# A change to a kernel

A Trainium2 kernel in Tile. Each change is traced through the code before it is run; then its result is given, and at the end why.

## The inputs

From the reference program:

~~~python
D_MODEL = 1024
BATCH = 1
SEQ = 256
DEPTH = 2
MLA_HEADS = 8
MLA_NOPE = 64
MLA_ROPE = 32
MLA_QK = MLA_NOPE + MLA_ROPE
MLA_V = 64
Q_LORA = 384
KV_LORA = 256
ROPE_THETA = 10000.0
Q_BLOCK = 128
MLA_WIDTH = MLA_HEADS * MLA_V
HG_HEADS = 4
HG_DK = 128
HG_DV = 128
HG_CHUNK = 32
HG_KW = HG_HEADS * HG_DK
HG_WIDTH = HG_HEADS * HG_DV
D_FF = -(-8 * D_MODEL // (3 * 256)) * 256
NORM_EPS = 1e-6
IN_SPLITS = (Q_LORA, KV_LORA, MLA_ROPE, HG_KW, HG_KW, HG_WIDTH, HG_WIDTH, D_MODEL, D_MODEL)
D_IN = sum(IN_SPLITS)
HEAD_DIM = 64
N_ATTN_HEADS = 8
N_KV_HEADS = 2
GQA_GROUP = N_ATTN_HEADS // N_KV_HEADS
ATTN_WIDTH = N_ATTN_HEADS * HEAD_DIM
KV_WIDTH = N_KV_HEADS * HEAD_DIM
ROPE_DIM = HEAD_DIM // 4
ROPE_THETA_2 = 500000.0
DILATED_PATTERNS = ((128, 1), (512, 4), (2048, 16))
ATTN_BLOCK = 128
SSM_HEAD_DIM = 64
SSM_HEADS = 16
SSM_INNER = SSM_HEADS * SSM_HEAD_DIM
SSM_GROUPS = 2
D_STATE = 128
CONV_WIDTH = 4
CHUNK = 128
CONV_CH = SSM_INNER + 2 * SSM_GROUPS * D_STATE
def setup_inputs(seed=0):
    out = dict(first_inputs(seed))
    for name, value in second_inputs(seed + 1).items():
        if name != "x":
            out[name + "_2"] = value
    return out
def setup_inputs(seed=0):
    import zlib
    import numpy as np
    out = dict(_drawn_inputs(seed))
    spreads = {}
    factors = {'mla_norm_cq': 8.0,
     'mla_norm_ckv': 8.0,
     'mla_q_norm': 8.0,
     'mla_k_norm': 8.0,
     'hg_out_norm': 3.833,
     'conv_b_2': 5.426,
     'ssm_norm_2': 14.013,
     'norm_ffn_2': 3.865,
     'final_norm_2': 8.146}
    for name, (base, spread) in spreads.items():
        noise = np.random.default_rng([zlib.crc32(name.encode()), seed]).standard_normal(out[name].shape)
        drawn = base * np.exp(spread * noise) if base else spread * noise
        out[name] = __import__('jax').numpy.asarray(drawn.astype(out[name].dtype))
    for name, factor in factors.items():
        out[name] = (out[name] * factor).astype(out[name].dtype)
    return out
~~~

## The kernel

This version passes the check below. Parts that the changes do not touch are left out, as marked.

~~~python
import math
from contextlib import ExitStack
import numpy as np
import concourse.bass as bass
import concourse.tile as tile
from concourse import mybir
from concourse._compat import with_exitstack
F32 = mybir.dt.float32
F32R = mybir.dt.float32r
I32 = mybir.dt.int32
U8 = mybir.dt.uint8
AF = mybir.ActivationFunctionType
ALU = mybir.AluOpType
AX = mybir.AxisListType
D = 1024
T = 256
P = 128
NC = D // P
DFF = 2816
NF = DFF // P
L = 2
NH = 8
EPS1 = 1e-6
EPS2 = 1e-5
RSQRT_SEED = 1597463007.0
NEG = -2.0 ** 99
QPERM = [0, 4, 1, 5, 2, 6, 3, 7]
LEVELS = (1, 2, 4, 8, 16)
def _cdiv(a, b):
    return -(-a // b)
def _unit(w, k0, kn, cols):
    blk = w[k0 * P:(k0 + kn) * P][:, cols]
    return np.ascontiguousarray(blk.reshape(kn, P, -1).transpose(1, 0, 2)).reshape(-1)
# ... lines 34 to 79 left out
def _plan_ffn(suffix, last):
# ... lines 81 to 84 left out
    if not last:
        for m in range(8):
            for k0 in (0, 11):
                u.append(("w_down" + suffix, k0, 11, r(128 * m, 128 * m + 128)))
    else:
        for h in range(2):
            for k0 in range(0, NF, 4):
                u.append(("w_down" + suffix, k0, min(4, NF - k0), r(512 * h, 512 * h + 512)))
    return u
def _plans():
    out = []
    for l in range(L):
        out.append((f"wa{l}", l, _plan_a()))
        out.append((f"fa{l}", l, _plan_ffn("", False)))
    for l in range(L):
        out.append((f"wb{l}", l, _plan_b()))
        out.append((f"fb{l}", l, _plan_ffn("_2", l == L - 1)))
    return out
def _usize(u):
    nm, k0, kn, cols = u
    return kn * len(cols) * (2 if isinstance(nm, tuple) else 1)
def _fm_cols():
    c, at = {}, 0
    def add(name, n):
        nonlocal at
        c[name] = (at, n)
        at += n
# ... lines 112 to 125 left out
    c, at = {}, 0
    def add(name, n):
        nonlocal at
        c[name] = (at, n)
        at += n
# ... lines 131 to 139 left out
def _const_cols():
    c, at = {}, 0
    def add(name, n):
        nonlocal at
        c[name] = (at, n)
        at += n
    add("ident", 128)
    add("triu", 128)
    add("ropec", 64)
    add("ropes", 64)
    add("invf", 8)
    return c, at
# ... lines 152 to 154 left out
    def put(name, v):
        o, w = cols[name]
        a[:, o:o + w] = np.asarray(v).reshape(P, w)
# ... lines 158 to 167 left out
    add = np.where(cnt > 0, np.log(np.maximum(cnt, 1).astype(np.float64)), NEG)
# ... lines 169 to 204 left out
    def put(name, v):
        o, w = cols[name]
        a[:, o:o + w] = v
    def fm(v):
        return v.reshape(-1, P).T
# ... lines 210 to 224 left out
    def swap(v):
        return np.concatenate([v[80:96], v[64:80]])
# ... lines 227 to 240 left out
def hybrid_stack_kernel(ctx: ExitStack, tc: tile.TileContext, A: dict, out: bass.AP,
                        stages=("a0", "a1", "b0", "b1"), final=True):
    nc = tc.nc
    V, S, G, PE = nc.vector, nc.scalar, nc.gpsimd, nc.tensor
    cp = ctx.enter_context(tc.tile_pool(name="cp", bufs=1))
    wp = ctx.enter_context(tc.tile_pool(name="wp", bufs=3))
    sp = ctx.enter_context(tc.tile_pool(name="sp", bufs=2))
    tp = ctx.enter_context(tc.tile_pool(name="tp", bufs=4))
    pm = ctx.enter_context(tc.tile_pool(name="pm", bufs=4, space=bass.MemoryType.PSUM))
    pq = ctx.enter_context(tc.tile_pool(name="pq", bufs=4, space=bass.MemoryType.PSUM))
    dp = ctx.enter_context(tc.tile_pool(name="dp", bufs=1, space=bass.MemoryType.DRAM))
    uid = [0]
    def nm(s):
        uid[0] += 1
        return f"{s}_{uid[0]}"
    def sb(tag, shape, dt=F32):
        return sp.tile(shape, dt, tag=tag, name=nm(tag), bufs=SLOTS[tag])
    def tiny(n, name="t"):
        return tp.tile([P, n], F32, tag=f"t{n}", name=nm(name), bufs=5 if n == 32 else 4 if n == 16 else 6)
    def psm():
        return pm.tile([P, 512], F32, tag="mm", name=nm("mm"))
    def psq(tag):
        return pq.tile([P, 512], F32, tag=tag, name=nm(tag), bufs=PSB[tag])
    WFB, WSB = 3, 6
    SLOTS = {"q": 4, "h": 4, "t": 4, "Z": 2, "Dm": 1, "sg": 1, "r": 8, "pr": 2, "PT": 2, "m": 2, "OF": 1, "hv": 2}
    PSB = {"at": 2, "rc": 2}
# ... lines 267 to 269 left out
    x = cp.tile([P, NC, T], F32, tag="x", name="x")
    pfm = cp.tile([P, nfm], F32, tag="pfm", name="pfm")
    prow = cp.tile([P, nrw], F32, tag="prow", name="prow")
    cst = cp.tile([P, ncs], F32, tag="cst", name="cst")
    hgm = cp.tile([P, len(LEVELS) + 1, P], U8, tag="hgm", name="hgm")
    pos_i = cp.tile([P, 2], I32, tag="pos", name="pos_i")
    ones = cp.tile([P, P], F32, tag="ones", name="ones")
# ... lines 277 to 284 left out
    G.tensor_copy(out=hgm, in_=hgi)
    nc.scalar.dma_start(out=pos_i, in_=A["pos"])
    V.memset(ones, 1.0)
    def fm(name, c=None):
        o, n = fmc[name]
        return pfm[:, o:o + n] if c is None else pfm[:, o + c:o + c + 1]
    def rw(name):
        o, n = rwc[name]
        return prow[:, o:o + n]
    def cs(name):
        o, n = csc[name]
        return cst[:, o:o + n]
    ident = cs("ident")
    triu = cs("triu")
    idr = cp.tile([P, P], F32R, tag="idr", name="idr")
    mskR = cp.tile([P, 896], F32R, tag="mskR", name="mskR")
    dilL = cp.tile([P, 384], F32R, tag="dilL", name="dilL")
    mst = sb("h", [P, 896])
    nc.scalar.dma_start(out=mst, in_=A["msk"])
    G.tensor_copy(out=idr, in_=ident)
    G.tensor_copy(out=mskR, in_=mst)
    G.tensor_tensor(out=dilL, in0=mst[:, 512:896], in1=mskR[:, 512:896].bitcast(F32), op=ALU.subtract)
    causR, caus1R, negR = mskR[:, 0:P], mskR[:, P:3 * P], mskR[:, 3 * P:4 * P]
    dil0R, dil1R = [mskR[:, 512:640], dilL[:, 0:P]], [mskR[:, 640:896], dilL[:, P:3 * P]]
    class Stream:
        def __init__(self, name, plan):
            self.ap, self.plan, self.i, self.off = A[name], plan, 0, 0
        def next(self):
            u = self.plan[self.i]
            n = _usize(u)
            kn = u[2]
            src = self.ap[self.off:self.off + P * n].rearrange("(p f) -> p f", p=P)
            per = n // kn
            res = []
            k = 0
            while k < kn:
                m = min(kn - k, 1024 // per)
                if kn - k - m == 1 and m > 1:
                    m = _cdiv(kn - k, 2)
                wf = wp.tile([P, 1024], F32, tag="wf", name=nm("wf"), bufs=WFB)
                wh = wp.tile([P, 1024], F32R, tag="wh", name=nm("wh"), bufs=WSB)
                wl = wp.tile([P, 1024], F32R, tag="wl", name=nm("wl"), bufs=WSB)
                c = m * per
                f = wf[:, :c]
                nc.sync.dma_start(out=f, in_=src[:, k * per:k * per + c])
                S.activation(wh[:, :c], f, AF.Copy)
                V.tensor_tensor(out=wl[:, :c], in0=f, in1=wh[:, :c].bitcast(F32), op=ALU.subtract)
                res.append((wh[:, :c].rearrange("p (k c) -> p k c", k=m),
                            wl[:, :c].rearrange("p (k c) -> p k c", k=m), m))
                k += m
            self.i += 1
            self.off += P * n
            return res
    streams = {n: Stream(n, p) for n, l, p in _plans()}
    def mm3(ps, sh, sl, mh, ml, start, stop):
        PE.matmul(ps, lhsT=sh, rhs=mh, start=start, stop=False)
        PE.matmul(ps, lhsT=sh, rhs=ml, start=False, stop=False)
        PE.matmul(ps, lhsT=sl, rhs=mh, start=False, stop=stop)
    def lin_fm(ps, units, c0, xh, xl):
        tot = sum(u[2] for u in units)
        k = 0
        for wh, wl, kn in units:
            for j in range(kn):
                mm3(ps, wh[:, j, c0:c0 + P], wl[:, j, c0:c0 + P], xh[k], xl[k], k == 0, k == tot - 1)
                k += 1
    def lin_tm(tiles, units, xh, xl, n, k0=0, first=True, last=True):
        tot = sum(u[2] for u in units)
        k = 0
        for wh, wl, kn in units:
            for j in range(kn):
                for t in range(2):
                    mm3(tiles[t], xh[k0 + k][:, t * P:t * P + P], xl[k0 + k][:, t * P:t * P + P],
                        wh[:, j, :n], wl[:, j, :n], first and k == 0, last and k == tot - 1)
                k += 1
    def rsqrt(src, n, scale, eps):
        v = tiny(n, "rv")
        y = tiny(n, "ry")
        a = tiny(n, "ra")
        V.tensor_scalar(out=v, in0=src, scalar1=scale, scalar2=eps, op0=ALU.mult, op1=ALU.add)
        V.tensor_scalar(out=y.bitcast(I32), in0=v.bitcast(I32), scalar1=-0.5, scalar2=RSQRT_SEED,
                        op0=ALU.mult, op1=ALU.add)
        for _ in range(3):
            V.tensor_tensor(out=a, in0=y, in1=y, op=ALU.mult)
            V.scalar_tensor_tensor(out=a, in0=a, scalar=-0.5, in1=v, op0=ALU.mult, op1=ALU.mult)
            V.scalar_tensor_tensor(out=y, in0=a, scalar=1.5, in1=y, op0=ALU.add, op1=ALU.mult)
        return y
    def split(dsth, dstl, src, scale=1.0):
        S.activation(dsth, src, AF.Copy if isinstance(scale, float) else AF.Identity, scale=scale)
        V.scalar_tensor_tensor(out=dstl, in0=src, scalar=scale, in1=dsth.bitcast(F32), op0=ALU.mult, op1=ALU.subtract)
    def norm_prep(gname, eps):
        xh = cp.tile([P, NC, T], F32R, tag="xh", name=nm("xh"))
        xl = cp.tile([P, NC, T], F32R, tag="xl", name=nm("xl"))
        for c in range(NC):
            split(xh[:, c], xl[:, c], x[:, c], fm(gname, c))
        ss = [psq("rc"), psq("rc")]
        for c in range(0, NC, 2):
            sq = sb("m", [P, 2, T])
# ... lines 382 to 390 left out
        dg = tp.tile([P, T], F32, tag="dg", name=nm("dg"), bufs=1)
        for t in range(2):
            V.tensor_scalar(out=dg[:, t * P:t * P + P], in0=ident, scalar1=r[:, t:t + 1], scalar2=None, op0=ALU.mult)
        pb = psq("rc")
        PE.matmul(pb[:, 0:T], lhsT=ones, rhs=dg, start=True, stop=True)
        rb = tp.tile([P, T], F32, tag="rb", name=nm("rb"), bufs=1)
        S.activation(rb, pb[:, 0:T], AF.Copy)
        return [xh[:, c] for c in range(NC)], [xl[:, c] for c in range(NC)], r, rb
    def rb2(rb):
        return rb.rearrange("p (o t) -> p o t", o=1).to_broadcast([P, 2, T])
    def transpose_split(src_of, nch, scale_of, ptags):
        hs, ls = [], []
        for c in range(0, nch, 2):
            ps = psq(ptags[c // 2 % len(ptags)]).rearrange("p (c t) -> p c t", c=2)
            m = min(2, nch - c)
            for j in range(m):
                for t in range(2):
                    PE.transpose(ps[:, j, t * P:t * P + P], src_of(c + j, t), ident)
            h = sb("r", [P, 2, T], F32R)
            l = sb("r", [P, 2, T], F32R)
            sc = [scale_of(c + j) for j in range(m)]
            if m == 2 and sc[0] is sc[1]:
                split(h, l, ps, sc[0])
            else:
                for j in range(m):
                    split(h[:, j], l[:, j], ps[:, j], sc[j])
            for j in range(m):
                hs.append(h[:, j])
                ls.append(l[:, j])
        return hs, ls
    def out_residual(st, hs, ls):
        for p in range(4):
            ps = psm().rearrange("p (m t) -> p m t", m=2)
            u = st.next()
            for m in range(2):
                lin_fm(ps[:, m], u, m * P, hs, ls)
            V.tensor_tensor(out=x[:, 2 * p:2 * p + 2], in0=x[:, 2 * p:2 * p + 2], in1=ps, op=ALU.add)
    def attention(units, qk, vs, maskR, out, kvh):
        for t, hs in units:
            n = t + 1
            nh = len(hs)
            ps = psq("at").rearrange("p (h k) -> p h k", h=nh)
            for i, m in enumerate(maskR[t]):
                PE.matmul(ps, lhsT=idr, rhs=m.rearrange("p (o k) -> p o k", o=1).to_broadcast([P, nh, n * P]),
                          start=i == 0, stop=False, skip_group_check=True)
            for h in range(nh):
                q, k = qk(hs[h], t)
                PE.matmul(ps[:, h], lhsT=q, rhs=k[:, 0:n * P], start=False, stop=True, skip_group_check=True)
            mx = tiny(nh, "mx")
            V.tensor_reduce(out=mx, in_=ps, axis=AX.X, op=ALU.max, negate=True)
            pr = sb("pr", [P, nh, n * P])
            for h in range(nh):
                S.activation(pr[:, h], ps[:, h], AF.Exp, bias=mx[:, h:h + 1])
            pt = psq("at").rearrange("p (h k) -> p h k", k=P)
            for i in range(4):
                PE.transpose(pt[:, i], pr.rearrange("p h (a k) -> p (h a) k", k=P)[:, i], ident)
            PT = sb("PT", [P, 4, P])
            S.activation(PT, pt, AF.Copy)
            po = psq("at")[:, 0:nh * 65].rearrange("p (h d) -> p h d", h=nh)
            for h in range(nh):
                for a in range(n):
                    PE.matmul(po[:, h], lhsT=PT[:, h * n + a], rhs=vs[a][:, kvh(hs[h])], start=a == 0, stop=a == n - 1)
            rs = tiny(nh, "rs")
            V.reciprocal(out=rs.rearrange("p (h o) -> p h o", o=1), in_=po[:, :, 64:65])
            step = hs[1] - hs[0]
            V.tensor_tensor(out=out[t][:, hs[0]:hs[-1] + 1:step], in0=po[:, :, 0:64],
                            in1=rs.rearrange("p (h o) -> p h o", o=1).to_broadcast([P, nh, 64]), op=ALU.mult)
    def hidden_slots():
        for tag in ("h", "t", "q"):
            for _ in range(4):
                s = sb(tag, [P, 2, 2, T], F32R)
                for j in range(2):
                    yield s[:, j]
    def ffn(st, gname, eps, last):
        xh, xl, r, rb = norm_prep(gname, eps)
        hh, hl = [], []
        slots = hidden_slots()
        for j in range(NF):
            u = st.next()
            ps = psm().rearrange("p (m t) -> p m t", m=2)
            for m in range(2):
# ... lines 472 to 477 left out
            if j % 2 == 0:
                h2, l2 = next(slots), next(slots)
            split(h2[:, j % 2], l2[:, j % 2], hid)
            hh.append(h2[:, j % 2])
            hl.append(l2[:, j % 2])
        if not last:
            for p in range(4):
                ps = psm().rearrange("p (m t) -> p m t", m=2)
                for m in range(2):
                    us = st.next() + st.next()
                    lin_fm(ps[:, m], us, 0, hh, hl)
                V.tensor_tensor(out=x[:, 2 * p:2 * p + 2], in0=x[:, 2 * p:2 * p + 2], in1=ps, op=ALU.add)
            return None
        pss = []
        for h in range(2):
# ... lines 493 to 495 left out
            for i in range(n):
                u = st.next()
                lin_tm(ps, u, hh, hl, 512, k0=k0, first=i == 0, last=i == n - 1)
                k0 += sum(v[2] for v in u)
# ... lines 500 to 506 left out
    def lower_bound():
        lbt = tp.tile([P, 9, 4], F32, tag="lbt", name="lbt", bufs=1)
        a0, a1 = fm("lb0"), fm("lb1")
        V.tensor_tensor(out=lbt[:, 0], in0=a0, in1=a1, op=ALU.max)
        V.tensor_tensor(out=lbt[:, 1], in0=a0, in1=lbt[:, 0], op=ALU.subtract)
        V.tensor_tensor(out=lbt[:, 2], in0=a1, in1=lbt[:, 0], op=ALU.subtract)
        S.activation(lbt[:, 1:3], lbt[:, 1:3], AF.Exp)
        V.tensor_tensor(out=lbt[:, 3], in0=lbt[:, 1], in1=lbt[:, 2], op=ALU.add)
        V.reciprocal(out=lbt[:, 3], in_=lbt[:, 3])
        V.tensor_tensor(out=lbt[:, 1], in0=lbt[:, 1], in1=lbt[:, 3], op=ALU.mult)
        V.tensor_tensor(out=lbt[:, 2], in0=lbt[:, 2], in1=lbt[:, 3], op=ALU.mult)
        V.tensor_tensor(out=lbt[:, 4], in0=lbt[:, 1], in1=lbt[:, 2], op=ALU.add)
        V.tensor_tensor(out=lbt[:, 4], in0=lbt[:, 4], in1=lbt[:, 1], op=ALU.subtract)
        V.tensor_scalar(out=lbt[:, 4], in0=lbt[:, 4], scalar1=0.0, scalar2=None, op0=ALU.max)
        V.tensor_scalar(out=lbt[:, 5], in0=lbt[:, 4], scalar1=-1.0, scalar2=1.0, op0=ALU.mult, op1=ALU.add)
        V.tensor_scalar(out=lbt[:, 6], in0=lbt[:, 5], scalar1=0.5, scalar2=None, op0=ALU.mult)
        V.tensor_tensor(out=lbt[:, 7], in0=lbt[:, 6], in1=lbt[:, 4], op=ALU.add)
        return lbt
    def layer_a(l):
# ... lines 526 to 529 left out
        gqk = tp.tile([P, 64], F32, tag="gqk", name=nm("gqk"), bufs=1)
        G.tensor_tensor(out=gqk, in0=rw(f"qn{l}")[:, :64], in1=rw(f"kn{l}")[:, :64], op=ALU.mult)
        tabs = []
        for g, gs in ((f"qn{l}", f"qsw{l}"), (f"kn{l}", f"ksw{l}")):
            ta = tp.tile([P, 2, 32], F32, tag="ta", name=nm("ta"), bufs=2)
            tb = tp.tile([P, 2, 32], F32, tag="tb", name=nm("tb"), bufs=2)
# ... lines 536 to 540 left out
        V.tensor_scalar(out=rhalf, in0=r, scalar1=0.5, scalar2=None, op0=ALU.mult)
        pcq = [psm(), psm()]
        lin_tm([p[:, :384] for p in pcq], st.next() + st.next(), xh, xl, 384)
        pkv = [psm(), psm()]
        lin_tm([p[:, :288] for p in pkv], st.next() + st.next(), xh, xl, 288)
        ssl = tiny(4, "ssl")
        kpe = tp.tile([P, 2, 32], F32, tag="kpe", name=nm("kpe"), bufs=1)
# ... lines 548 to 554 left out
        V.tensor_scalar(out=ssl[:, 0:2], in0=ssl[:, 0:2], scalar1=256.0 / 384.0, scalar2=None, op0=ALU.mult)
        rl = rsqrt(ssl, 4, 1.0 / 256, EPS1)
        for t in range(2):
# ... lines 558 to 560 left out
            V.tensor_scalar(out=c[:, 384:], in0=pkv[t][:, :256], scalar1=r[:, t:t + 1], scalar2=rl[:, 2 + t:3 + t],
                            op0=ALU.mult, op1=ALU.mult)
        ch, cl = transpose_split(lambda c, t: cn[t][:, c * P:c * P + P], 5,
                                 lambda c: fm(f"ncq{l}", c) if c < 3 else fm(f"nckv{l}", c - 3), ("at",))
        def pair_fm(dst):
            for p in range(2):
                ps = psm().rearrange("p (m t) -> p m t", m=2)
                u = st.next()
                for m in range(2):
                    lin_fm(ps[:, m], u, m * P, xh, xl)
                V.tensor_tensor(out=dst[:, 2 * p:2 * p + 2], in0=ps, in1=rb2(rb), op=ALU.mult)
        hf = sb("q", [P, 4, T])
        pair_fm(hf)
        PP = sb("h", [P, 4, T])
        SP = sb("h", [P, 4, T])
        kk = sb("h", [P, 4, T])
        S.activation(PP, hf, AF.Tanh, scale=0.5)
        S.activation(kk, hf, AF.Sigmoid, scale=-1.0)
        if l == 0:
            V.tensor_scalar(out=PP, in0=PP, scalar1=0.5, scalar2=0.5, op0=ALU.mult, op1=ALU.add)
        else:
            for c in range(4):
                V.tensor_scalar(out=PP[:, c], in0=PP[:, c], scalar1=lbt[:, 6, c:c + 1], scalar2=lbt[:, 7, c:c + 1],
# ... lines 584 to 587 left out
        av = [tp.tile([P, 8, 65], F32, tag="av", name=nm("av"), bufs=2) for _ in range(2)]
        ssh = tiny(32, "ssh")
        for t in range(2):
            G.memset(av[t][:, :, 64:65], 1.0)
        for hlf in range(2):
            ps = [psm(), psm()]
            lin_tm([p[:, :384] for p in ps], st.next(), ch, cl, 384)
            for t in range(2):
                S.activation(qs[t][:, 4 * hlf:4 * hlf + 4], ps[t][:, :384].rearrange("p (h d) -> p h d", h=4), AF.Copy)
        ps = [psm(), psm()]
        lin_tm(ps, st.next(), ch, cl, 512, k0=3)
        for t in range(2):
            S.activation(ks[t][:, :, 0:64], ps[t].rearrange("p (h d) -> p h d", h=8), AF.Copy)
        ps = [psm(), psm()]
        lin_tm(ps, st.next(), ch, cl, 512, k0=3)
        for t in range(2):
            S.activation(av[t][:, :, 0:64], ps[t].rearrange("p (h d) -> p h d", h=8), AF.Copy)
        ssp = tiny(2, "ssp")
        for t in range(2):
# ... lines 607 to 613 left out
            jk = tp.tile([P, 32], F32, tag="jk32", name=nm("jk"), bufs=2)
# ... lines 615 to 618 left out
            rt = tp.tile([P, 8, 32], F32, tag="rt", name=nm("rt"), bufs=1)
            G.tensor_tensor(out=rt[:, :, 0:16], in0=qs[t][:, :, 80:96],
                            in1=tb[:, t:t + 1, 0:16].to_broadcast([P, 8, 16]), op=ALU.mult)
            G.tensor_tensor(out=rt[:, :, 16:32], in0=qs[t][:, :, 64:80],
                            in1=tb[:, t:t + 1, 16:32].to_broadcast([P, 8, 16]), op=ALU.mult)
            G.tensor_tensor(out=qs[t][:, :, 64:96], in0=qs[t][:, :, 64:96],
                            in1=ta[:, t:t + 1].to_broadcast([P, 8, 32]), op=ALU.mult)
            G.tensor_tensor(out=qs[t][:, :, 64:96], in0=qs[t][:, :, 64:96], in1=rt, op=ALU.add)
            G.tensor_tensor(out=qs[t][:, :, 0:64], in0=qs[t][:, :, 0:64],
                            in1=gqk.rearrange("p (o d) -> p o d", o=1).to_broadcast([P, 8, 64]), op=ALU.mult)
            ta, tb = tabs[1]
            kr = tp.tile([P, 2, 32], F32, tag="kr", name=nm("kr"), bufs=1)
# ... lines 631 to 633 left out
            G.tensor_tensor(out=kr[:, 0], in0=kr[:, 0], in1=kr[:, 1], op=ALU.add)
            G.tensor_copy(out=ks[t][:, :, 64:96], in_=kr[:, 0:1].to_broadcast([P, 8, 32]))
        rh = rsqrt(ssh, 32, 1.0 / 96, EPS1)
        qT = [sb("t", [96, 4, T]) for _ in range(2)]
        kT = [sb("t", [96, 4, T]) for _ in range(2)]
        for t in range(2):
            for src, dst, o, sc in ((qs, qT, 0, 96.0 ** -0.5), (ks, kT, 16, 1.0)):
                V.tensor_tensor(out=src[t], in0=src[t],
                                in1=rh[:, o + 8 * t:o + 8 * t + 8].rearrange("p (h o) -> p h o", o=1).to_broadcast([P, 8, 96]),
                                op=ALU.mult)
                for hlf in range(2):
                    pst = psq("at").rearrange("p (h t) -> p h t", h=4)
                    for h in range(4):
                        PE.transpose(pst[0:96, h], src[t][:, 4 * hlf + h], ident)
                    S.activation(dst[hlf][:, :, t * P:t * P + P], pst[0:96], AF.Copy, scale=sc)
        qq = sb("h", [P, 4, T])
        pair_fm(qq)
        pv = [psm(), psm()]
        lin_tm(pv, st.next() + st.next(), xh, xl, 512)
        hv = [sb("hv", [P, 512]) for _ in range(2)]
        for t in range(2):
            S.activation(hv[t], pv[t], AF.Identity, scale=r[:, t:t + 1])
        ao4 = sb("sg", [P, 2, 8, 64])
        ao = [ao4[:, t] for t in range(2)]
        units = [(0, list(range(4 * g, 4 * g + 4))) for g in range(2)] + [(1, [2 * g, 2 * g + 1]) for g in range(4)]
        attention(units, lambda h, t: (qT[h // 4][:, h % 4, t * P:t * P + P], kT[h // 4][:, h % 4]), av,
                  ([causR], [caus1R]), ao, lambda h: h)
        oah, oal = transpose_split(lambda c, t: ao[t].rearrange("p h d -> p (h d)")[:, c * P:c * P + P], 4, lambda c: 1.0, ("at",))
        Dm = sb("Dm", [P, 2, 4, P])
        G.memset(Dm, 0.0)
        Dv = Dm.rearrange("p b h t -> p (b h) t")
        OF = sb("OF", [P, 4, P])
        for b in range(2):
            ps = psq("rc").rearrange("p (h t) -> p h t", h=4)
            for h in range(4):
                PE.matmul(ps[:, h], lhsT=kk[:, h, b * P:b * P + P], rhs=qq[:, h, b * P:b * P + P], start=True, stop=True)
            V.copy_predicated(out=Dm[:, b], mask=hgm[:, 5:6].to_broadcast([P, 4, P]), data=ps)
        for h in (1, 2, 4, 8, 16, 32, 64, 128):
            n2 = T // (2 * h)
            def hv4(z):
                return z.rearrange("p c (n a h) -> p (c n) a h", a=2, h=h)
            PPv, SPv, qv, kv = hv4(PP), hv4(SP), hv4(qq), hv4(kk)
            Z = sb("Z", [P, 4, T])
            Zv = hv4(Z)
            V.tensor_tensor(out=Zv[:, :, 1], in0=qv[:, :, 1], in1=PPv[:, :, 1], op=ALU.mult)
            if h == 1:
                G.tensor_copy(out=Zv[:, :, 0], in_=kv[:, :, 0])
            else:
                V.tensor_tensor(out=Zv[:, :, 0], in0=kv[:, :, 0], in1=SPv[:, :, 0], op=ALU.mult)
            if h < 128:
                if h == 1:
                    G.tensor_copy(out=SPv[:, :, 0], in_=PPv[:, :, 1])
                    G.memset(SPv[:, :, 1], 1.0)
                else:
                    V.tensor_tensor(out=SPv[:, :, 0], in0=SPv[:, :, 0],
                                    in1=PPv[:, :, 1, h - 1:h].to_broadcast([P, 4 * n2, h]), op=ALU.mult)
                V.tensor_tensor(out=PPv[:, :, 1], in0=PPv[:, :, 1],
                                in1=PPv[:, :, 0, h - 1:h].to_broadcast([P, 4 * n2, h]), op=ALU.mult)
                ps = psq("rc").rearrange("p (g t) -> p g t", g=8)
                for b in range(2):
                    for hd in range(4):
# ... lines 695 to 697 left out
                if h <= 16:
                    li = LEVELS.index(h)
                    mk = hgm[:, li, 0:64].rearrange("p (o n h) -> p o n h", o=1, h=h).to_broadcast([P, 8, 64 // h, h])
                    V.copy_predicated(out=Dv.rearrange("p g (n a h) -> p g n a h", a=2, h=h)[:, :, :, 1],
                                      mask=mk, data=ps.rearrange("p g (n h) -> p g n h", h=h))
                else:
                    for n in range(64 // h):
                        o = n * 2 * h
                        S.activation(Dv[o:o + h, :, o + h:o + 2 * h], ps[o:o + h, :, n * h:n * h + h], AF.Copy)
            else:
                ps = psq("rc").rearrange("p (h t) -> p h t", h=4)
                for hd in range(4):
                    PE.matmul(ps[:, hd], lhsT=Z[:, hd, 0:P], rhs=Z[:, hd, P:T], start=True, stop=True)
                S.activation(OF, ps, AF.Copy)
        ssr = tiny(8, "ssr")
        rr = tiny(8, "rr")
        po = []
        for t in range(2):
            ps = psq("rc")
            for hd in range(4):
                o = ps[:, hd * P:hd * P + P]
                if t == 0:
                    PE.matmul(o, lhsT=Dm[:, 0, hd], rhs=hv[0][:, hd * P:hd * P + P], start=True, stop=True)
                else:
                    PE.matmul(o, lhsT=OF[:, hd], rhs=hv[0][:, hd * P:hd * P + P], start=True, stop=False)
                    PE.matmul(o, lhsT=Dm[:, 1, hd], rhs=hv[1][:, hd * P:hd * P + P], start=False, stop=True)
            sq = sb("m", [P, 4, P])
            S.activation(sq, ps.rearrange("p (h d) -> p h d", h=4), AF.Square)
            V.tensor_reduce(out=ssr[:, 4 * t:4 * t + 4], in_=sq, axis=AX.X, op=ALU.add)
            po.append(ps)
        r0 = rsqrt(ssr, 8, 1.0 / P, EPS1)
        for t in range(2):
# ... lines 730 to 732 left out
        for which in range(2):
            for t in range(2):
                th[which, t] = sb("q", [P, D])
            for hlf in range(2):
                ps = [psm(), psm()]
                lin_tm(ps, st.next() + st.next(), xh, xl, 512)
                for t in range(2):
                    S.activation(th[which, t][:, 512 * hlf:512 * hlf + 512], ps[t], AF.Tanh, scale=rhalf[:, t:t + 1])
        pg = [psm(), psm()]
        lin_tm(pg, st.next() + st.next(), xh, xl, 512)
        sg = sb("sg", [P, 2, 512])
        for t in range(2):
            S.activation(sg[:, t], pg[t], AF.Tanh, scale=rhalf[:, t:t + 1])
            V.scalar_tensor_tensor(out=sg[:, t], in0=sg[:, t], scalar=1.0, in1=pg[t], op0=ALU.add, op1=ALU.mult)
        for t in range(2):
            for hd in range(4):
                sl = slice(hd * P, hd * P + P)
                V.scalar_tensor_tensor(out=sg[:, t, sl], in0=po[t][:, sl], scalar=rr[:, 4 * t + hd:4 * t + hd + 1],
                                       in1=sg[:, t, sl], op0=ALU.mult, op1=ALU.mult)
        hgn = fm(f"hgn{l}", 0)
        obh, obl = transpose_split(lambda c, t: sg[:, t, c * P:c * P + P], 4, lambda c: hgn, ("rc",))
        for which, (oh, ol) in enumerate(((oah, oal), (obh, obl))):
            for hlf in range(2):
                ps = [psm(), psm()]
# ... lines 757 to 766 left out
    def rotary_tables():
        pf = tiny(2, "pf")
        V.tensor_copy(out=pf, in_=pos_i)
        ang = tp.tile([P, 2, 8], F32, tag="ang", name="ang", bufs=1)
        for t in range(2):
            V.tensor_scalar(out=ang[:, t], in0=cs("invf"), scalar1=pf[:, t:t + 1], scalar2=None, op0=ALU.mult)
        two_pi = 2.0 * math.pi
        c1 = 6.28125
# ... lines 775 to 777 left out
        ta = cp.tile([P, 2, 16], F32, tag="rota", name="rota")
        tb = cp.tile([P, 2, 16], F32, tag="rotb", name="rotb")
        res = []
        for shift in (0.0, math.pi / 2):
            k = tp.tile([P, 2, 8], F32, tag="rk", name=nm("rk"), bufs=2)
            rr = tp.tile([P, 2, 8], F32, tag="rr", name=nm("rr"), bufs=2)
# ... lines 784 to 791 left out
            pl = 3.1415925
            V.tensor_scalar(out=rr, in0=rr, scalar1=pl, scalar2=-pl, op0=ALU.min, op1=ALU.max)
            S.activation(rr, rr, AF.Sin)
            res.append(rr)
        si, co = res
        V.tensor_copy(out=ta[:, :, 0:8], in_=co)
        V.tensor_copy(out=ta[:, :, 8:16], in_=co)
        V.tensor_scalar(out=tb[:, :, 0:8], in0=si, scalar1=-1.0, scalar2=None, op0=ALU.mult)
        V.tensor_copy(out=tb[:, :, 8:16], in_=si)
        return ta, tb
    def layer_b(l, rot):
# ... lines 803 to 806 left out
        V.tensor_scalar(out=rhalf, in0=r, scalar1=0.5, scalar2=None, op0=ALU.mult)
        pk = [psm(), psm()]
        lin_tm([p[:, :272] for p in pk], st.next() + st.next(), xh, xl, 272)
        pqq = [psm(), psm()]
        lin_tm(pqq, st.next() + st.next(), xh, xl, 512)
        dtt = tp.tile([P, 2, 16], F32, tag="dtt", name=nm("dtt"), bufs=1)
        aq, ak, av = [], [], []
        def rotate(z, n, t):
            t2 = tp.tile([P, 8, 16], F32, tag="rt2", name=nm("rt2"), bufs=1)
            G.tensor_tensor(out=t2[:, :n, 0:8], in0=z[:, :, 8:16], in1=rotb[:, t:t + 1, 0:8].to_broadcast([P, n, 8]), op=ALU.mult)
            G.tensor_tensor(out=t2[:, :n, 8:16], in0=z[:, :, 0:8], in1=rotb[:, t:t + 1, 8:16].to_broadcast([P, n, 8]), op=ALU.mult)
            G.tensor_tensor(out=z[:, :, 0:16], in0=z[:, :, 0:16], in1=rota[:, t:t + 1].to_broadcast([P, n, 16]), op=ALU.mult)
            G.tensor_tensor(out=z[:, :, 0:16], in0=z[:, :, 0:16], in1=t2[:, :n], op=ALU.add)
        for t in range(2):
            rt = r[:, t:t + 1]
            V.scalar_tensor_tensor(out=dtt[:, t], in0=pk[t][:, 256:272], scalar=rt, in1=rw(f"dtb{l}"), op0=ALU.mult, op1=ALU.add)
            kt = tp.tile([P, 2, 64], F32, tag="akt", name=nm("akt"), bufs=2)
            S.activation(kt.rearrange("p h d -> p (h d)"), pk[t][:, 0:128], AF.Identity, scale=rt)
            vt = tp.tile([P, 8, 65], F32, tag="av", name=nm("avb"), bufs=2)
# ... lines 826 to 828 left out
            ak.append(kt.rearrange("p h d -> p (h d)"))
            av.append(vt)
        aqt = sb("q", [P, 2, 8, 64])
        for t in range(2):
# ... lines 833 to 842 left out
        S.activation(e, e, AF.Exp, scale=-1.0)
        V.tensor_scalar(out=sgm, in0=e, scalar1=2.0, scalar2=None, op0=ALU.add)
        V.reciprocal(out=sgm, in_=sgm)
        V.tensor_tensor(out=sgm, in0=sgm, in1=e, op=ALU.mult)
        V.tensor_tensor(out=z2, in0=sgm, in1=sgm, op=ALU.mult)
        V.tensor_scalar(out=pol, in0=z2, scalar1=2.0 / 17, scalar2=None, op0=ALU.mult)
        for kf in (15, 13, 11, 9, 7, 5, 3):
            V.scalar_tensor_tensor(out=pol, in0=pol, scalar=2.0 / kf, in1=z2, op0=ALU.add, op1=ALU.mult)
        V.scalar_tensor_tensor(out=pol, in0=pol, scalar=2.0, in1=sgm, op0=ALU.add, op1=ALU.mult)
        V.scalar_tensor_tensor(out=dv, in0=dv, scalar=0.0, in1=pol, op0=ALU.max, op1=ALU.add)
        an = tiny(16, "an")
        S.activation(an, rw(f"alog{l}"), AF.Exp)
        aa = tp.tile([P, 2, 16], F32, tag="aa", name=nm("aa"), bufs=1)
        for t in range(2):
            V.scalar_tensor_tensor(out=aa[:, t], in0=dtt[:, t], scalar=-1.0, in1=an, op0=ALU.mult, op1=ALU.mult)
        psa = psq("rc")
        PE.matmul(psa[:, 0:32], lhsT=triu, rhs=aa.rearrange("p t h -> p (t h)"), start=True, stop=True)
        PE.matmul(psa[:, 32:48], lhsT=ones, rhs=aa[:, 0], start=True, stop=True)
        acs = tp.tile([P, 2, 16], F32, tag="acs", name=nm("acs"), bufs=1)
        S.activation(acs.rearrange("p t h -> p (t h)"), psa[:, 0:32], AF.Copy)
        ea1 = tiny(16, "ea1")
        S.activation(ea1, psa[:, 16:32], AF.Exp)
        dec = tiny(16, "dec")
        V.tensor_tensor(out=dec, in0=psa[:, 32:48], in1=acs[:, 0], op=ALU.subtract)
        S.activation(dec, dec, AF.Exp)
        pT = psq("rc")
        PE.transpose(pT[0:32, 0:P], acs.rearrange("p t h -> p (t h)"), ident)
        arow = tp.tile([32, P], F32, tag="arow", name=nm("arow"), bufs=1)
        S.activation(arow, pT[0:32, 0:P], AF.Copy)
        ad = dp.tile([32, P], F32, tag="ad", name=nm("ad"), bufs=1)
        nc.sync.dma_start(out=ad, in_=arow)
        decay = []
        for t in range(2):
            for h0 in range(0, 16, 4):
                E = sb("r", [P, 4, P])
                nc.sync.dma_start(out=E, in_=ad[16 * t + h0:16 * t + h0 + 4].partition_broadcast(P))
                for h in range(4):
                    G.tensor_scalar(out=E[:, h], in0=E[:, h], scalar1=acs[:, t, h0 + h:h0 + h + 1], scalar2=0.0,
                                    op0=ALU.subtract, op1=ALU.min)
                S.activation(E, E, AF.Exp)
                decay.append(E)
        def bc(ap, g0, n, w):
            return ap[:, g0:g0 + n].rearrange("p (h o) -> p h o", o=1).to_broadcast([P, n, w])
        qT = sb("t", [P, 4, T])
        kT = sb("OF", [P, T])
        ps = psq("at")
        for t in range(2):
            PE.transpose(ps[:, t * P:t * P + P], ak[t], ident)
        S.activation(kT, ps[:, 0:T], AF.Copy)
        for t in range(2):
            ps = psq("at").rearrange("p (c k) -> p c k", c=4)
            for c in range(4):
                PE.transpose(ps[:, c], aq[t][:, c * P:c * P + P], ident)
            S.activation(qT[:, :, t * P:t * P + P], ps, AF.Copy, scale=0.125)
        ao4 = sb("sg", [P, 2, 8, 64])
        ao = [ao4[:, t] for t in range(2)]
        units = [(0, [0, 2, 4, 6]), (0, [1, 3, 5, 7]), (1, [0, 2]), (1, [4, 6]), (1, [1, 3]), (1, [5, 7])]
        def qk(i, t):
            h0 = (i % 2) * 64
            return qT[h0:h0 + 64, i // 2, t * P:t * P + P], kT[h0:h0 + 64]
        attention(units, qk, av, (dil0R, dil1R), ao, lambda i: i % 2)
        mh, ml = transpose_split(lambda c, t: ao[t].rearrange("p h d -> p (h d)")[:, c * P:c * P + P], 4, lambda c: 1.0, ("at",))
        cwo, cbo = fmc[f"convw{l}"][0], fmc[f"convb{l}"][0]
        wh2 = tp.tile([P, 60], F32, tag="wh2", name=nm("wh2"), bufs=1)
        G.tensor_scalar(out=wh2, in0=pfm[:, cwo:cwo + 60], scalar1=0.5, scalar2=None, op0=ALU.mult)
        conv = {}
        for i, p in enumerate((4, 5, 0, 1, 2, 3)):
            if i % 2 == 0:
                c4 = sb("t", [P, 2, 2, T])
            ps = psm().rearrange("p (m t) -> p m t", m=2)
            u = st.next()
            for m in range(2):
                lin_fm(ps[:, m], u, m * P, xh, xl)
            xp = sb("Z", [P, 2, T + 4])
            G.memset(xp[:, :, 0:3], 0.0)
            V.tensor_tensor(out=xp[:, :, 3:T + 3], in0=ps, in1=rb2(rb), op=ALU.mult)
            cv = c4[:, i % 2]
            for m in range(2):
                c = 2 * p + m
                w = lambda j: wh2[:, 4 * c + j:4 * c + j + 1]
                S.activation(cv[:, m], xp[:, m, 0:T], AF.Identity, scale=w(0), bias=wh2[:, 48 + c:49 + c])
                for j in range(1, 4):
                    V.scalar_tensor_tensor(out=cv[:, m], in0=xp[:, m, j:j + T], scalar=w(j), in1=cv[:, m],
                                           op0=ALU.mult, op1=ALU.add)
            tz = sb("m", [P, 2, T])
            S.activation(tz, cv, AF.Tanh)
            V.scalar_tensor_tensor(out=cv, in0=tz, scalar=1.0, in1=cv, op0=ALU.add, op1=ALU.mult)
            conv[p] = cv
        Bm, Cm = conv[4], conv[5]
        xsT = [sb("h", [P, D]) for _ in range(2)]
        xg = [sb("h", [P, D]) for _ in range(2)]
        for t in range(2):
            for g in range(2):
                ps = psq("rc").rearrange("p (c k) -> p c k", c=4)
                for c in range(4):
                    PE.transpose(ps[:, c], conv[2 * g + c // 2][:, c % 2, t * P:t * P + P], ident)
                S.activation(xsT[t][:, 512 * g:512 * g + 512], ps.rearrange("p c k -> p (c k)"), AF.Copy)
            xv3 = xsT[t].rearrange("p (h d) -> p h d", d=64)
            V.tensor_tensor(out=xg[t].rearrange("p (h d) -> p h d", d=64), in0=xv3, in1=bc(dtt[:, t], 0, 16, 64), op=ALU.mult)
            G.tensor_tensor(out=xv3, in0=xv3, in1=bc(rw(f"dsk{l}"), 0, 16, 64), op=ALU.mult)
        xgd = sb("q", [P, D])
        G.tensor_tensor(out=xgd.rearrange("p (h d) -> p h d", d=64), in0=xg[0].rearrange("p (h d) -> p h d", d=64),
                        in1=bc(dec, 0, 16, 64), op=ALU.mult)
        cb3 = sb("Dm", [P, 3, 2, P])
        cbs = []
        for i, (a, b) in enumerate(((0, 0), (1, 1), (0, 1))):
            ps = psq("rc")
            for g in range(2):
                PE.matmul(ps[:, g * P:g * P + P], lhsT=Bm[:, g, a * P:a * P + P], rhs=Cm[:, g, b * P:b * P + P], start=True, stop=True)
            cb = cb3[:, i]
            psv = ps[:, 0:T].rearrange("p (g t) -> p g t", g=2)
            if i < 2:
                V.tensor_tensor(out=cb, in0=psv, in1=triu.rearrange("p (o t) -> p o t", o=1).to_broadcast([P, 2, P]), op=ALU.mult)
            else:
                S.activation(cb, psv, AF.Copy)
            cbs.append(cb)
        for t in range(2):
            for g in range(2):
                py = psq("rc")
                for q4 in range(2):
                    h0 = 8 * g + 4 * q4
                    E = decay[4 * t + 2 * g + q4]
                    V.tensor_tensor(out=E, in0=E, in1=cbs[t][:, g:g + 1].to_broadcast([P, 4, P]), op=ALU.mult)
                    for h in range(4):
                        o = (4 * q4 + h) * 64
                        PE.matmul(py[:, o:o + 64], lhsT=E[:, h], rhs=xg[t][:, (h0 + h) * 64:(h0 + h) * 64 + 64], start=True, stop=True)
                sl = slice(512 * g, 512 * g + 512)
                yt = xsT[t][:, sl]
                V.tensor_tensor(out=yt, in0=yt, in1=py, op=ALU.add)
                if t == 1:
                    pf = psq("rc")
                    PE.matmul(pf, lhsT=cbs[2][:, g], rhs=xgd[:, sl], start=True, stop=True)
                    tmp = sb("hv", [P, 8, 64])
                    V.tensor_tensor(out=tmp, in0=pf.rearrange("p (h d) -> p h d", d=64), in1=bc(ea1, 8 * g, 8, 64), op=ALU.mult)
                    G.tensor_tensor(out=yt, in0=yt, in1=tmp.rearrange("p h d -> p (h d)"), op=ALU.add)
        sz = [sb("q", [P, D]) for _ in range(2)]
        for hlf in range(2):
            ps = [psm(), psm()]
            lin_tm(ps, st.next() + st.next(), xh, xl, 512)
            for t in range(2):
                z = sz[t][:, 512 * hlf:512 * hlf + 512]
                S.activation(z, ps[t], AF.Tanh, scale=rhalf[:, t:t + 1])
                V.scalar_tensor_tensor(out=z, in0=z, scalar=1.0, in1=ps[t], op0=ALU.add, op1=ALU.mult)
        out_residual(st, mh, ml)
        sss = tiny(4, "sss")
        for t in range(2):
            for g in range(2):
                sl = slice(512 * g, 512 * g + 512)
                yt = xsT[t][:, sl]
                V.scalar_tensor_tensor(out=yt, in0=yt, scalar=rhalf[:, t:t + 1], in1=sz[t][:, sl], op0=ALU.mult, op1=ALU.mult)
                jk = sb("hv", [P, 512])
                S.activation(jk, yt, AF.Square, accum_out=sss[:, 2 * t + g:2 * t + g + 1])
        rs = rsqrt(sss, 4, 1.0 / 512, EPS2)
        for t in range(2):
            for g in range(2):
                sl = slice(512 * g, 512 * g + 512)
                V.tensor_scalar(out=xsT[t][:, sl], in0=xsT[t][:, sl], scalar1=rs[:, 2 * t + g:2 * t + g + 1], scalar2=None, op0=ALU.mult)
        yh, yl = transpose_split(lambda c, t: xsT[t][:, c * P:c * P + P], 8, lambda c: fm(f"ssmn{l}", c), ("at", "rc"))
        out_residual(st, yh, yl)
        return ffn(streams[f"fb{l}"], f"nffn_b{l}", EPS2, l == L - 1)
    pss = None
    rot = None
    for sname in stages:
        l = int(sname[1])
        if sname[0] == "a":
            layer_a(l)
        else:
            if rot is None:
                rot = rotary_tables()
# ... lines 1012 to 1022 left out
    V.tensor_tensor(out=sso[:, 0:2], in0=sso[:, 0:2], in1=sso[:, 2:4], op=ALU.add)
# ... lines 1024 to 1030 left out
def kernel(**inputs):
    import concourse.bacc as _bacc
    from concourse.bass_utils import run_bass_kernel_spmd as _run
    nc = _bacc.Bacc("TRN2", target_bir_lowering=False, num_devices=1)
    arrays = {f"in_{k}": np.ascontiguousarray(v) for k, v in host_layout(inputs).items()}
    A = {k[3:]: nc.dram_tensor(k, v.shape, mybir.dt.from_np(v.dtype), kind="ExternalInput").ap() for k, v in arrays.items()}
    out = nc.dram_tensor("out_0", (T, D), F32, kind="ExternalOutput").ap()
    with tile.TileContext(nc, schedule_with_timeline_sim=True) as tc:
        hybrid_stack_kernel(tc, A, out)
    r = _run(nc, [arrays], core_ids=[0])
    return r.results[0]["out_0"].reshape(1, T, D)
~~~

## The check

Each version is built for the chip and then run in the instruction-level simulator with its race detector on. The run must end, and the outputs must be finite and agree with the reference within bounds. A version can fail by a data race, a semaphore race, a deadlock, NaN or inf, wrong values, a read of memory that it has not written, or a refusal by the build. The simulator fills memory that was never written with NaN and refuses most reads of bytes that still belong to an earlier tile. Tile gives a tile its slot at its first write; tiles of one tag take their slots in the order in which the code first writes them, while other ready work may be reordered; a deadlock over slots is found when the kernel is built.

## Change 1, to the kernel above

~~~diff
--- before.py
+++ after.py
@@ -1,3 +1,4 @@
+import itertools
 import math
 from contextlib import ExitStack
 import numpy as np
@@ -425,11 +426,12 @@
             for m in range(2):
                 lin_fm(ps[:, m], u, m * P, hs, ls)
             V.tensor_tensor(out=x[:, 2 * p:2 * p + 2], in0=x[:, 2 * p:2 * p + 2], in1=ps, op=ALU.add)
-    def attention(units, qk, vs, maskR, out, kvh):
-        for t, hs in units:
+    def attention(units, qk, vs, maskR, out, kvh, tags):
+        for u, (t, hs) in enumerate(units):
             n = t + 1
             nh = len(hs)
-            ps = psq("at").rearrange("p (h k) -> p h k", h=nh)
+            tag = tags[u % len(tags)]
+            ps = psq(tag).rearrange("p (h k) -> p h k", h=nh)
             for i, m in enumerate(maskR[t]):
                 PE.matmul(ps, lhsT=idr, rhs=m.rearrange("p (o k) -> p o k", o=1).to_broadcast([P, nh, n * P]),
                           start=i == 0, stop=False, skip_group_check=True)
@@ -441,12 +443,12 @@
             pr = sb("pr", [P, nh, n * P])
             for h in range(nh):
                 S.activation(pr[:, h], ps[:, h], AF.Exp, bias=mx[:, h:h + 1])
-            pt = psq("at").rearrange("p (h k) -> p h k", k=P)
+            pt = psq(tag).rearrange("p (h k) -> p h k", k=P)
             for i in range(4):
                 PE.transpose(pt[:, i], pr.rearrange("p h (a k) -> p (h a) k", k=P)[:, i], ident)
             PT = sb("PT", [P, 4, P])
             S.activation(PT, pt, AF.Copy)
-            po = psq("at")[:, 0:nh * 65].rearrange("p (h d) -> p h d", h=nh)
+            po = psq(tag)[:, 0:nh * 65].rearrange("p (h d) -> p h d", h=nh)
             for h in range(nh):
                 for a in range(n):
                     PE.matmul(po[:, h], lhsT=PT[:, h * n + a], rhs=vs[a][:, kvh(hs[h])], start=a == 0, stop=a == n - 1)
@@ -657,7 +659,7 @@
         ao = [ao4[:, t] for t in range(2)]
         units = [(0, list(range(4 * g, 4 * g + 4))) for g in range(2)] + [(1, [2 * g, 2 * g + 1]) for g in range(4)]
         attention(units, lambda h, t: (qT[h // 4][:, h % 4, t * P:t * P + P], kT[h // 4][:, h % 4]), av,
-                  ([causR], [caus1R]), ao, lambda h: h)
+                  ([causR], [caus1R]), ao, lambda h: h, ("at",))
         oah, oal = transpose_split(lambda c, t: ao[t].rearrange("p h d -> p (h d)")[:, c * P:c * P + P], 4, lambda c: 1.0, ("at",))
         Dm = sb("Dm", [P, 2, 4, P])
         G.memset(Dm, 0.0)
@@ -865,6 +867,8 @@
         dec = tiny(16, "dec")
         V.tensor_tensor(out=dec, in0=psa[:, 32:48], in1=acs[:, 0], op=ALU.subtract)
         S.activation(dec, dec, AF.Exp)
+        def bc(ap, g0, n, w):
+            return ap[:, g0:g0 + n].rearrange("p (h o) -> p h o", o=1).to_broadcast([P, n, w])
         pT = psq("rc")
         PE.transpose(pT[0:32, 0:P], acs.rearrange("p t h -> p (t h)"), ident)
         arow = tp.tile([32, P], F32, tag="arow", name=nm("arow"), bufs=1)
@@ -872,17 +876,15 @@
         ad = dp.tile([32, P], F32, tag="ad", name=nm("ad"), bufs=1)
         nc.sync.dma_start(out=ad, in_=arow)
         decay = []
+        neg4 = negR.bitcast(F32).rearrange("p (o t) -> p o t", o=1).to_broadcast([P, 4, P])
         for t in range(2):
             for h0 in range(0, 16, 4):
                 E = sb("r", [P, 4, P])
                 nc.sync.dma_start(out=E, in_=ad[16 * t + h0:16 * t + h0 + 4].partition_broadcast(P))
-                for h in range(4):
-                    G.tensor_scalar(out=E[:, h], in0=E[:, h], scalar1=acs[:, t, h0 + h:h0 + h + 1], scalar2=0.0,
-                                    op0=ALU.subtract, op1=ALU.min)
+                G.tensor_tensor(out=E, in0=E, in1=bc(acs[:, t], h0, 4, P), op=ALU.subtract)
+                G.tensor_tensor(out=E, in0=E, in1=neg4, op=ALU.add)
                 S.activation(E, E, AF.Exp)
                 decay.append(E)
-        def bc(ap, g0, n, w):
-            return ap[:, g0:g0 + n].rearrange("p (h o) -> p h o", o=1).to_broadcast([P, n, w])
         qT = sb("t", [P, 4, T])
         kT = sb("OF", [P, T])
         ps = psq("at")
@@ -900,7 +902,7 @@
         def qk(i, t):
             h0 = (i % 2) * 64
             return qT[h0:h0 + 64, i // 2, t * P:t * P + P], kT[h0:h0 + 64]
-        attention(units, qk, av, (dil0R, dil1R), ao, lambda i: i % 2)
+        attention(units, qk, av, (dil0R, dil1R), ao, lambda i: i % 2, ("at", "rc"))
         mh, ml = transpose_split(lambda c, t: ao[t].rearrange("p h d -> p (h d)")[:, c * P:c * P + P], 4, lambda c: 1.0, ("at",))
         cwo, cbo = fmc[f"convw{l}"][0], fmc[f"convb{l}"][0]
         wh2 = tp.tile([P, 60], F32, tag="wh2", name=nm("wh2"), bufs=1)
@@ -929,11 +931,12 @@
             V.scalar_tensor_tensor(out=cv, in0=tz, scalar=1.0, in1=cv, op0=ALU.add, op1=ALU.mult)
             conv[p] = cv
         Bm, Cm = conv[4], conv[5]
+        both = itertools.cycle(("at", "rc"))
         xsT = [sb("h", [P, D]) for _ in range(2)]
         xg = [sb("h", [P, D]) for _ in range(2)]
         for t in range(2):
             for g in range(2):
-                ps = psq("rc").rearrange("p (c k) -> p c k", c=4)
+                ps = psq(next(both)).rearrange("p (c k) -> p c k", c=4)
                 for c in range(4):
                     PE.transpose(ps[:, c], conv[2 * g + c // 2][:, c % 2, t * P:t * P + P], ident)
                 S.activation(xsT[t][:, 512 * g:512 * g + 512], ps.rearrange("p c k -> p (c k)"), AF.Copy)
@@ -946,19 +949,15 @@
         cb3 = sb("Dm", [P, 3, 2, P])
         cbs = []
         for i, (a, b) in enumerate(((0, 0), (1, 1), (0, 1))):
-            ps = psq("rc")
+            ps = psq(next(both))
             for g in range(2):
                 PE.matmul(ps[:, g * P:g * P + P], lhsT=Bm[:, g, a * P:a * P + P], rhs=Cm[:, g, b * P:b * P + P], start=True, stop=True)
             cb = cb3[:, i]
-            psv = ps[:, 0:T].rearrange("p (g t) -> p g t", g=2)
-            if i < 2:
-                V.tensor_tensor(out=cb, in0=psv, in1=triu.rearrange("p (o t) -> p o t", o=1).to_broadcast([P, 2, P]), op=ALU.mult)
-            else:
-                S.activation(cb, psv, AF.Copy)
+            S.activation(cb.rearrange("p g t -> p (g t)"), ps[:, 0:T], AF.Copy)
             cbs.append(cb)
         for t in range(2):
             for g in range(2):
-                py = psq("rc")
+                py = psq(next(both))
                 for q4 in range(2):
                     h0 = 8 * g + 4 * q4
                     E = decay[4 * t + 2 * g + q4]
@@ -970,7 +969,7 @@
                 yt = xsT[t][:, sl]
                 V.tensor_tensor(out=yt, in0=yt, in1=py, op=ALU.add)
                 if t == 1:
-                    pf = psq("rc")
+                    pf = psq(next(both))
                     PE.matmul(pf, lhsT=cbs[2][:, g], rhs=xgd[:, sl], start=True, stop=True)
                     tmp = sb("hv", [P, 8, 64])
                     V.tensor_tensor(out=tmp, in0=pf.rearrange("p (h d) -> p h d", d=64), in1=bc(ea1, 8 * g, 8, 64), op=ALU.mult)
~~~

### Trace

1. The diff, hunk by hunk.
   - `import itertools` is added.
   - `attention` gains `tags`. The score, transpose and output tiles of unit u take `tags[u % len(tags)]`, PSUM tags "at" or "rc".
   - Layer a passes `("at",)`.
   - `bc` moves up in layer b.
   - The decay loop replaces four `G.tensor_scalar` calls by two `G.tensor_tensor` calls on E (tag "r") with a broadcast `acs` and `neg4`, a view of `mskR`.
   - Layer b passes `("at", "rc")` to `attention`.
   - `both` cycles "at", "rc" over the xsT transposes, the cb products, `py` and `pf`.
   - The triangular multiply on cb is replaced by a plain copy.

2. PSUM space. `PSB = {"at": 2, "rc": 2}` and the "mm" tag has 4 slots. Each tile is [P, 512] fp32, 2048 bytes, one bank. 4 + 2 + 2 = 8 banks, the number the Trainium skill's PSUM page gives. No new tag is added, so the space is unchanged.

3. Layer a attention: `tags[u % 1]` is always "at", for all six units. Same tiles, same order as before.

4. `bc` moved: it is a pure function of its arguments and is defined in layer b before the decay loop calls it. `bc(acs[:, t], h0, 4, P)` slices [P, 16] to [P, 4], views it [P, 4, 1] and broadcasts to [P, 4, 128]; E is [P, 4, 128]. At t=0, h0=0 columns 0 to 3 of `acs` are read; at t=1, h0=12 columns 12 to 15. `acs` is written by `S.activation(acs..., psa[:, 0:32], AF.Copy)` before that.

5. GpSimd operands: E, `acs` and `mskR` are all SBUF, so the rule that this engine cannot touch PSUM is kept. `mskR` is written by `G.tensor_copy(out=mskR, in_=mst)` before, all 896 columns, so `negR`, columns 384 to 511, is written. The in-place chain subtract, add, Exp is ordered by tile dependencies.

6. Mask values: does `neg4` hold 0 where t >= s and NEG elsewhere? E has s on partitions and t on the free axis, so it must be the transposed causal form. The host lines that fill `msk` are left out; this stays open. If it does, -2^99 plus a finite difference gives Exp of a huge negative number, 0, and the removed `triu` multiply is replaced. The clamp at 0 on kept entries matters only to rounding, as `aa` is the step times a negative number, so the running sum falls.

7. Layer b attention: unit 0 "at", unit 1 "rc", and so on to unit 5 "rc". In one unit ps is read by max and Exp, then pt, then po; with 2 slots po waits for ps, which is freed by the Exps before po is needed. At entry "rc" tiles `psa` and `pT` are fully consumed by `acs`, `ea1`, `dec` and `arow`. No cycle there.

8. After attention: `mh, ml = transpose_split(..., 4, ..., ("at",))`. Its loop is c = 0, 2: two "at" tiles, each filled by four transposes. Each is released only after `split(h, l, ps, ...)`, which writes `h = sb("r", ...)` and `l = sb("r", ...)`. So four "r" slots are needed. `SLOTS` gives "r": 8.

9. Who holds "r" then? The decay loop runs 2 x 4 = 8 trips, each with `E = sb("r", [P, 4, P])`, kept in `decay`. All 8 are live until the `py` loop: `V.tensor_tensor(out=E, in0=E, in1=cbs[t]...)` and the matmul `lhsT=E[:, h]`. The mh tiles are ninth to twelfth in "r" order, so the first `h` needs the slot of one of the `decay` tiles, hence the matmuls of a `py`. Was this safe in the old code? There the xsT, cb, `py` and `pf` tiles were all "rc", so the two blocked "at" tiles stopped nobody, and `py` could go ahead and free the "r" slots.

10. With the change, the "at" order after attention is: mh tile 0, mh tile 1, then the draws of `both`. The draws are xsT (t0,g0) "at", (t0,g1) "rc", (t1,g0) "at", (t1,g1) "rc"; cb i=0 "at", i=1 "rc", i=2 "at"; `py` (t0,g0) "rc", (t0,g1) "at", (t1,g0) "rc", its `pf` "at", `py` (t1,g1) "rc", its `pf` "at".

11. Does something free an "at" slot before xsT (t0,g0) needs one? Both slots can be taken by mh tiles 0 and 1, first written earlier in the code. xsT (t0,g0) needs mh tile 0 released. That release needs the split into `h` and `l`, which need the slots of two `decay` tiles. Those need `py` matmuls to run, first in the code those of `py` (t0,g0). That `py` reads `xg[0]`, made from `xsT[0]`, whose first half comes from the very "at" tile that waits, and `cbs[0]`, whose PSUM tile is also a later "at" tile.

12. Can a schedule escape? First writes in one tag follow code order, so xsT cannot take an "at" slot ahead of the mh tiles, and mh cannot take "r" slots ahead of decay. A single free "r" slot would not be enough, and there is none: eight tiles for eight slots, of 512 fp32 each. The chain "at" -> "r" -> `py` -> xsT -> "at" closes on every order.

13. Remaining places briefly: the cb copy writes `cb.rearrange("p g t -> p (g t)")`, 256 columns from `ps[:, 0:T]`, both matmuls having written them; shapes agree. `cbs[2]` stays unmasked, as it was. The `py` matmuls cover columns 0 to 511. `tmp` in "hv" is unchanged.

14. Weighing: the open mask content of step 6 would show only in values, after a build. The slot cycle of steps 8 to 12 is certain on every schedule and met while the kernel is built, in the first layer b. The forecast is a deadlock over the "at" PSUM slots and the "r" slots.

Verdict before the run: it deadlocks (chance of passing: 4 in 100).

### Result

The version deadlocked.

~~~text
DeadlockException: Deadlock detected!
Tile r_1592_9407 (needed by I-9409, InstActivation from kernel.py::373) is waiting for a slot of tag 'r' of pool 'sp' (bufs=8); all of that tag's slots are held by r_1535_9185, r_1536_9190, r_1537_9195, r_1538_9200, r_1539_9205, r_1540_9210, r_1541_9215, r_1542_9220.
Tile at_1659_9879 (needed by I-9880, InstMatmult from kernel.py::941) is waiting for a slot of tag 'at' of pool 'pq' (bufs=2); all of that tag's slots are held by at_1591_9402, at_1594_9411.
Tile Z_2251_13637 (needed by I-13638, InstMemset from kernel.py::919) is waiting for a slot of tag 'Z' of pool 'sp' (bufs=2); all of that tag's slots are held by Z_2232_13486, Z_2241_13561.
Tile wh_1751_10405 (needed by I-10408, InstActivation from kernel.py::331) is waiting for a slot of tag 'wh' of pool 'wp' (bufs=6); all of that tag's slots are held by wh_1708_10140, wh_1712_10172, wh_1716_10204, wh_1720_10236, wh_1744_10343, wh_1747_10349.
Tile wf_1760_10472 (needed by I-10475, InstDMACopy from kernel.py::330) is waiting for a slot of tag 'wf' of pool 'wp' (bufs=3); all of that tag's slots are held by wf_1750_10404, wf_1753_10410, wf_1757_10466.
If the tiles on a line above must be live at the same time, raise bufs= for their tag or give some of them another tag.
  line 1037, in kernel: with tile.TileContext(nc, schedule_with_timeline_sim=True) as tc:
~~~

## Trying a fix

Steps 8 to 12 found this cycle: `at_1591` and `at_1594` are the mh tiles, `r_1592` their blocked split output, `r_1535` to `r_1542` the eight `decay` tiles, and `at_1659` the waiting xsT tile. Drawing the mh tiles after the `py` loop breaks it.

~~~diff
--- before.py
+++ after.py
@@ -904,5 +904,4 @@
             return qT[h0:h0 + 64, i // 2, t * P:t * P + P], kT[h0:h0 + 64]
         attention(units, qk, av, (dil0R, dil1R), ao, lambda i: i % 2, ("at", "rc"))
-        mh, ml = transpose_split(lambda c, t: ao[t].rearrange("p h d -> p (h d)")[:, c * P:c * P + P], 4, lambda c: 1.0, ("at",))
         cwo, cbo = fmc[f"convw{l}"][0], fmc[f"convb{l}"][0]
         wh2 = tp.tile([P, 60], F32, tag="wh2", name=nm("wh2"), bufs=1)
@@ -975,4 +974,5 @@
                     V.tensor_tensor(out=tmp, in0=pf.rearrange("p (h d) -> p h d", d=64), in1=bc(ea1, 8 * g, 8, 64), op=ALU.mult)
                     G.tensor_tensor(out=yt, in0=yt, in1=tmp.rearrange("p h d -> p (h d)"), op=ALU.add)
+        mh, ml = transpose_split(lambda c, t: ao[t].rearrange("p h d -> p (h d)")[:, c * P:c * P + P], 4, lambda c: 1.0, ("at",))
         sz = [sb("q", [P, D]) for _ in range(2)]
         for hlf in range(2):
~~~

The "at" draws of `both` now precede mh in "at" order, so the `py` matmuls can run and free `decay` slots without it. The order of "r" tiles stays decay, mh, yh, and no space is added. `ao4` keeps its only "sg" slot longer, with no printed draw of that tag in between. The content of `negR`, filled in left-out lines, is the main remaining risk, for values; its separate name beside `causR` makes the transposed form likely. Chance of passing: 88 in 100.

The patched version passed the check.

The run confirms that the moved `transpose_split` cures the fault; the patched version was not run on a chip. All of change 1 stays. Given up is the freedom to run the mh transposes before the `py` loop, and `ao4` holds its "sg" slot until then. The forecast guessed at left-out lines for `negR`; the pass bears it out within the check's bounds. The code shows no second place to mend.

## Why change 1 failed

The deciding rule comes from the check's description: tiles of one tag are first written in code order, so a tile moved to a tag waits behind the earlier tiles of that tag. The draws of `both` put the first xsT tile behind the two mh tiles, which hold both "at" slots and are released only after a split that needs "r" slots.

On a chip. The build stops while the instructions are being ordered, so no program exists and nothing reaches a chip.

The trace in hindsight. The verdict before the run was right, and steps 8 to 12 decided it; they hold. A recount of step 10 agrees: 4 xsT, 3 cb, 4 `py` and 2 `pf` draws make 13, and every odd draw is "at". So cb i=0, the fifth, is "at", as step 11 says, while `py` (t0,g0), the eighth, is "rc".

Step 6 rested on left-out mask lines; the patched version keeps `neg4` and passes, which settles that doubt within the check's bounds.

To carry over. When a change moves tiles onto another tag, list the earlier tiles of that tag in code order and check whether releasing them needs a slot that only work behind the moved tiles can free.
